# Two-layer transformer block with index-selected attention, gating and per-layer embeddings

A Trainium2 kernel in raw Bass, and a series of changes to it. Each change is traced through the code, then its result is given.

The kernel runs two layers over 256 tokens held as two blocks of 128, with separate programs for the sync, GpSimd, scalar, vector and tensor engines. The four compute engines walk one shared list, `STEPS`, each acting on the step kinds that it has a branch for, while the sync queue streams weight units into `raw` and lent buffers. Each unit is split: the scalar engine copies a high part into `w_hi`, mostly whole units at a time, and the vector engine subtracts it to leave `w_lo`, so that the tensor engine can sum high and low products in PSUM. The eight PSUM tensors are four `proj` banks, two `sc` banks, `tr` and `pv`, and they are reused from chunk to chunk. All order between engines comes from counted semaphores such as `hi_done`, `lo_done`, `h_done` and `unit_used`.

## The inputs

The reference program's inputs, by name, type and shape:

~~~text
x: float32 [1, 256, 1024]
p: float32 [2, 1, 256, 256]
pre_norm_g: float32 [2, 1024]
w_in: float32 [2, 1024, 4420]
w_out: float32 [2, 1024, 1024]
post_norm_g: float32 [2, 1024]
lambda_q1: float32 [2, 64]
lambda_k1: float32 [2, 64]
lambda_q2: float32 [2, 64]
lambda_k2: float32 [2, 64]
subln_g: float32 [2, 128]
w_ple_gate: float32 [2, 1024, 1024]
w_ple_proj: float32 [2, 256, 1024]
ple_norm_g: float32 [2, 1024]
~~~

## The kernel

This version passes the check below. Parts that the changes do not touch are left out, as marked.

~~~python
import math
from contextlib import ExitStack
import concourse.bass as bass
from concourse import mybir
DEPTH, SEQ, D_MODEL, D_PLE = 2, 256, 1024, 256
P = 128
NB = SEQ // P
KT = D_MODEL // P
HEAD = 64
CHUNK = 64
TOPK = min(256, SEQ // 4)
D_HALF = D_MODEL // 2
A_HEADS, B_HEADS, IDX_HEADS = 8, 4, 4
ROT = HEAD // 4
EPS = 1e-6
NEG = -1e30
INADMISSIBLE = -1e38
TAKEN = -3e38
IDX_W = IDX_HEADS * HEAD + HEAD + IDX_HEADS
N = 512
_sizes = [D_HALF, D_HALF, D_HALF, IDX_HEADS * HEAD, HEAD, IDX_HEADS, D_HALF, D_HALF, D_HALF, D_HALF, D_HALF]
_off = [sum(_sizes[:i]) for i in range(len(_sizes))]
COL = dict(QA=_off[0], KA=_off[1], VA=_off[2], IDX=_off[3], GA=_off[6], QB=_off[7], KB=_off[8], VB=_off[9],
           GB=_off[10])
KU = 2
IN_CHUNKS = ["IDX", "QB", "KB", "VB", "QA", "KA", "VA", "GB", "GA"]
UNITS = [("PLE", n, 0, KU, N) for n in range(2)]
for _c in IN_CHUNKS:
    UNITS += [(_c, 0, k, KU, IDX_W if _c == "IDX" else N) for k in range(0, KT, KU)]
WO_K = [4, 6, 0, 2]
for _c in ("WO", "WG"):
    UNITS += [(_c, n, k, KU, N) for n in range(2) for k in (WO_K if _c == "WO" else range(0, KT, KU))]
U = len(UNITS)
FIRST = {}
for _i, _u in enumerate(UNITS):
    FIRST.setdefault(_u[0], _i)
FIRST_OF = {}
for _i, _u in enumerate(UNITS):
    FIRST_OF.setdefault((_u[0], _u[1]), _i)
LAST_OF = {(_u[0], _u[1]): _i for _i, _u in enumerate(UNITS)}
UQ = KT // KU
B0_ORDER = [("PLE", 0), ("PLE", 1)] + [(c, 0) for c in IN_CHUNKS] + [("WO", 0), ("WO", 1), ("WG", 0), ("WG", 1)]
RAW_SLOTS, SLOTS = 5, 10
LENT = range(RAW_SLOTS, RAW_SLOTS + 6)
START = 10
HOLD = 2
LEAD, PACE = 8, 1.75
WARM = 5
UE = KU * N
PLACE = dict(
    lam=15,
    QB=[5, 3],
    KB=[9, 12],
    QA=[25, 29],
    KA=[32, 37],
    S=[12, 15, 18, 34, 42, 43],
    E=[13, 16, 24, 36, 42, 43],
    R=[16, 16, 19, 19, 24, 24, 40, 43, 44, 44, 44, 45],
    PT=[19, 23, 26, 40, 41, 45, 46, 50, 51],
    PV=[20, 25, 28, 42, 52, 52],
# ... lines 61 to 65 left out
S_WITH = {1: 2, 4: 5}
def layer_steps(L):
    out = []
    def mms(chunk, order, side):
        for i, (u, b) in enumerate(order):
            out.append(("mm", FIRST[chunk] + u, b))
            out.extend(side.get(i, ()))
    both = [(u, b) for u in range(UQ) for b in range(NB)]
    one = lambda b, n=UQ: [(u, b) for u in range(n)]
    ple = [(n, b) for n in range(2) for b in range(NB)]
    t8 = lambda src, b: [("t8", src, b, 0), ("t8", src, b, 1)]
    y8 = lambda b, half: [("t8", "y", b, half)]
    if L == 0:
        i0 = FIRST["IDX"]
        out += [("g8",), ("pT", 0), ("wh", 0), ("gb", 0), ("plo",), ("hp", 0), ("wl", 0), ("hr", 0, 0), ("hr", 0, 1),
                ("wh", 1), ("mm", 0, 0), ("mm", 0, 1), ("gb", 1), ("hg", 0, 0), ("hp", 1), ("hg", 0, 1), ("hr", 1, 0),
                ("emb", 0, 0), ("wl", 1), ("tp", 0, 0), ("emb", 0, 1), ("hr", 1, 1), ("ta", 0, 0), ("tp", 0, 1),
                ("wh", i0), ("mm", 1, 0), ("tl", 0, 0), ("hi", i0, 0), ("lo", i0, 0), ("wh", i0 + 1), ("hg", 1, 0),
                ("hi", i0 + 1, 0), ("hg", 1, 1), ("tp", 1, 0), ("ta", 0, 1), ("mm", 1, 1), ("wh", i0 + 2), ("tl", 0, 1)]
        out += [("hi", i0 + 2, 0), ("wh", i0 + 3), ("lo", i0 + 1, 0), ("lo", i0 + 2, 0), ("ta", 1, 0), ("tp", 1, 1),
                ("wl", i0), ("sq", 0), ("tl", 1, 0), ("hi", i0 + 3, 0), ("lo", i0 + 3, 0), ("hi", i0, 1), ("ta", 1, 1),
                ("wl", i0 + 1), ("wh", i0 + 4), ("hi", i0 + 1, 1), ("wl", i0 + 2), ("lo", i0, 1), ("lo", i0 + 1, 1),
                ("tl", 1, 1), ("mm", i0, 0), ("sq", 1), ("mm", i0 + 1, 0), ("wl", i0 + 3), ("mm", i0, 1),
# ... lines 89 to 157 left out
def build(nc, x, p, pre_norm_g, w_in, w_out, post_norm_g, lambda_q1, lambda_k1, lambda_q2, lambda_k2, subln_g,
          w_ple_gate, w_ple_proj, ple_norm_g, rope, out):
    fp32, f32r, bf16 = mybir.dt.float32, mybir.dt.float32r, mybir.dt.bfloat16
    ALU, ACT, AX = mybir.AluOpType, mybir.ActivationFunctionType, mybir.AxisListType
    STEPS, HIGH, LOW = all_steps()
    ctx = ExitStack()
    with ctx:
        def sb(name, shape, dt=fp32):
            return ctx.enter_context(nc.sbuf_tensor(name, shape, dt))
        def sem(name):
            return ctx.enter_context(nc.semaphore(name))
# ... lines 169 to 223 left out
        proj = [ctx.enter_context(nc.psum_tensor(f"proj{i}", [P, N], fp32)) for i in range(4)]
        sc = [ctx.enter_context(nc.psum_tensor(f"sc{i}", [P, N], fp32)) for i in range(2)]
        tr = ctx.enter_context(nc.psum_tensor("tr", [P, N], fp32))
        pv = ctx.enter_context(nc.psum_tensor("pv", [P, N], fp32))
# ... lines 228 to 268 left out
        def raw_turn(g):
            return divmod(g if g < RAW_SLOTS else g - len(LENT), RAW_SLOTS)
        def landing(g, width):
            return (lent[g] if g in LENT else raw[:, raw_turn(g)[1], :])[:, 0:width]
        def landed(g):
            turn, slot = raw_turn(g)
            return (first_in[g - RAW_SLOTS], 16) if g in LENT else (raw_in[slot], 16 * (turn + 1))
        def h_index(L, b, half):
            return 2 * b + half + 1 if L == 0 else 2 * L + 2 + b + 1
        def bank_of(chunk, n, b, L=1):
            if chunk == "PLE":
                return 2 * n + b
            if chunk in ("WO", "WG"):
                return 2 * b + n
            return 2 + b if chunk in ("QB", "GA") else b
        def wait_sum(eng, L, chunk, n, b):
            if b == 0:
                eng.wait_ge(b0_done, L * len(B0_ORDER) + B0_ORDER.index((chunk, n)) + 1)
            else:
                eng.wait_ge(unit_used, L * U + LAST_OF[chunk, n] + 1)
        Z_ORDER = ["QB", "KB", "QA", "KA"]
        def z_view(chunk, b):
            half = Z_ORDER.index(chunk) % 2
            return work[:, b, half * N:(half + 1) * N]
        tr_steps = [s for s in layer_steps(0) if s[0] in ("TI", "T", "PT")]
        TRN = len(tr_steps)
        QK_WHOLE = [("QB", 0), ("QA", 0)]
        QK_SPLIT = [s[1:] for s in tr_steps if s[0] == "T" and s[1:] not in QK_WHOLE]
        def tr_index(L, s):
            return L * TRN + tr_steps.index(s) + 1
        def s_task(i):
            g, r = divmod(i, 6)
            if r < 2:
                return g, 0, list(range(r, 8, 2)), P
            q, odd = divmod(r - 2, 2)
            return g, 1, [4 * q + odd, 4 * q + odd + 2], SEQ
        def pt_task(n):
            if n < 3:
                si = [0, 2, 4][n]
                _, b, maps, keys = s_task(si)
                return 0, b, [(m // 2, kt, si, j * keys + kt * P)
                              for j, m in enumerate(maps) for kt in range(b + 1)]
            if n < 5:
                return 1, 0, [(h, 0, 6 + h % 2, h // 2 * P) for h in range(4 * (n - 3), 4 * (n - 2))]
            q, j = divmod(n - 5, 2)
            return 1, 1, [(4 * q + 2 * j + odd, kt, 8 + 2 * q + odd, j * SEQ + kt * P)
                          for kt in range(2) for odd in range(2)]
        PT_OF_S = {}
# ... lines 317 to 319 left out
        PV_TASKS = [[0], [1], [2], [3, 4], [5, 6], [7, 8]]
        PV_OF_PT = {n: m for m, members in enumerate(PV_TASKS) for n in members}
        PV_GROUP = [(0, 0, [0]), (0, 1, [1, 2]), (1, 0, [3]), (1, 1, [4, 5])]
        def s_bank(i):
            return proj[2 + i % 2] if i // 2 in S_WITH.values() else sc[i % 2]
        def pt_slot(n):
            return kT[:, :, :] if n == 8 else pT[:, n % 3, :, :]
        T8_BASE = dict(h=0, y=4, x=8)
        def t8_index(kind, b, half):
            return T8_BASE[kind] + 2 * b + (1 - half if kind == "y" else half)
        NQ = N // 2
        tail_ssq = ssq[:, 1, 1, :]
        tail_bank = [proj[3], tr]
        def tail_cols(q, tile):
            return tile[:, 1, N + q * NQ:N + (q + 1) * NQ]
        def dots_of(b, odd):
            return [tr, pv][odd][:, 0:2 * P] if b == 0 else sc[odd][:, :]
        block = ctx.enter_context(nc.Block())
        @block.sync
        def _(sp):
            def load_x(b):
                sp.dma_start(resid[:, b, :], x[0, b * P:(b + 1) * P, :]).then_inc(x_in[b], 16)
            sp.dma_start(p_raw[:, :, :], p[0, 0].rearrange("(q j) d -> q j d", j=2)).then_inc(p_in[0], 16)
            for g in range(DEPTH * U):
                L, u = divmod(g, U)
                chunk, n, k0, nk, cols = UNITS[u]
                if chunk == "PLE":
                    src = w_ple_proj[L, :, n * N:(n + 1) * N]
                elif chunk == "WO":
                    src = w_out[L, k0 * P:(k0 + nk) * P, n * N:(n + 1) * N]
                elif chunk == "WG":
                    src = w_ple_gate[L, k0 * P:(k0 + nk) * P, n * N:(n + 1) * N]
                else:
                    src = w_in[L, k0 * P:(k0 + nk) * P, COL[chunk]:COL[chunk] + cols]
                if g > LENT[-1]:
                    sp.wait_ge(lo_done, g - RAW_SLOTS + 1 if raw_turn(g)[0] > 1 else raw_turn(g)[1] + 1)
                sp.dma_start(landing(g, nk * cols).rearrange("p (k n) -> p k n", k=nk),
                             src.rearrange("(k p) n -> p k n", p=P)).then_inc(landed(g)[0], 16)
                if g == 1:
                    load_x(0)
                    load_x(1)
                elif g == 5:
                    sp.dma_start(rot_tab[:, :, :], rope.rearrange("(b p) r -> p b r", p=P)).then_inc(rope_in, 16)
            for i in range(2 * NB):
                b, n = divmod(i, 2)
                sp.wait_ge(x2_done, (DEPTH - 1) * 4 + i + 1)
                sp.dma_start(out[0, b * P:(b + 1) * P, n * N:(n + 1) * N], resid[:, b, n * N:(n + 1) * N])\
                    .then_inc(stored, 16)
            sp.wait_ge(stored, 16 * 2 * NB)
        @block.gpsimd
        def _(pool):
            chain = [0]
            def link(ins):
                chain[0] += 1
                ins.then_inc(pool_chain, 1)
                pool.wait_ge(pool_chain, chain[0])
            def bcast(vec):
                return vec.partition_broadcast(P)
            def load_p(L):
                pool.dma_start(p_raw[:, :, :], p[L, 0].rearrange("(q j) d -> q j d", j=2)).then_inc(p_in[L], 16)
            def load_small(L):
                for i, v in enumerate((lambda_q1, lambda_q2, lambda_k1, lambda_k2)):
                    pool.dma_start(lam_in[:, i, :], bcast(v[L, :])).then_inc(small_in, 16)
                pool.dma_start(g_sub[:, :], bcast(subln_g[L, :])).then_inc(small_in, 16)
            nc.gpsimd.memset(minus_half[:, :], -0.5)
            link(nc.gpsimd.memset(ident[:, :], 0.0))
            nc.gpsimd.affine_select(out=ident[:, :], in_=ident[:, :], compare_op=ALU.not_equal, fill=1.0, base=0,
                                    pattern=[[-1, P]], channel_multiplier=1).then_inc(const_done, 1)
            link(nc.gpsimd.memset(causal[:, :], 0.0))
            nc.gpsimd.memset(causal[0:CHUNK, SEQ - CHUNK:SEQ], NEG).then_inc(const_done, 1)
            rot_user = [None]
            def rope_rows(view, heads, b, done, value):
                if rot_user[0]:
                    pool.wait_ge(*rot_user[0])
                rot_user[0] = (done, value)
                lo_half, hi_half = view[:, :, 0:ROT // 2], view[:, :, ROT // 2:ROT]
                def table(t, cols):
                    return t[:, b:b + 1, cols].to_broadcast([P, heads, cols.stop - cols.start])
# ... lines 398 to 404 left out
            def inv_sqrt(i, L, b):
                pool.wait_ge(var_done[i], L * 2 + b + 1)
                nc.gpsimd.tensor_tensor(rstd[:, i, b:b + 1], var[:, i, b:b + 1], minus_half[:, 0:1],
                                        ALU.pow).then_inc(rstd_done[i], 1)
            for pos, (L, s) in enumerate(STEPS):
                kind = s[0]
                if kind == "mm":
# ... lines 412 to 415 left out
                    if chunk == "IDX":
                        pool.wait_ge(rope_in, 16)
                        pool.wait_ge(idx_out, L * 2 + b + 1)
                        rope_rows(z_idx[:, b, :].rearrange("p (h d) -> p h d", d=HEAD), 6, b, rope_idx,
                                  L * 2 + b + 1)
                    elif chunk in Z_ORDER:
                        pool.wait_ge(z_out, L * 8 + Z_ORDER.index(chunk) * 2 + b + 1)
                        rope_rows(z_view(chunk, b).rearrange("p (h d) -> p h d", d=HEAD), 8, b, rope_z,
                                  L * 8 + Z_ORDER.index(chunk) * 2 + b + 1)
                elif kind == "hv":
                    b = s[1]
                    pool.wait_ge(varh_done, L * 2 + b + 1)
                    nc.gpsimd.tensor_tensor(rstd_h[:, b, :], var_h[:, b, :], minus_half[:, :], ALU.pow)\
                        .then_inc(rstdh_done, 1)
# ... lines 430 to 439 left out
                if kind == "pT" and 0 < s[1] < DEPTH - 1:
                    pool.wait_ge(ptr_done, s[1] + 1)
                    load_p(s[1] + 1)
                if kind == "T" and s[1:] == ("KB", 0) and L == 0:
                    load_small(0)
                    pool.wait_ge(lo_done, LENT[-1] + 1)
                    pool.wait_ge(ptr_done, 1)
                    load_p(1)
                    pool.dma_start(g_ple[:, :], bcast(ple_norm_g[0, :])).then_inc(gple_in, 16)
                    pool.dma_start(g_norm[:, :], bcast(post_norm_g[0, :])).then_inc(gpost_in, 16)
                if kind == "t8" and s[1:] == ("h", 1, 1) and L > 0:
                    pool.wait_ge(h_done, h_index(L, 1, 1))
                    pool.dma_start(g_norm[:, :], bcast(post_norm_g[L, :])).then_inc(gpost_in, 16)
                if kind == "post1" and s[1] == 1 and L + 1 < DEPTH:
                    pool.wait_ge(x1_done, L * 2 + 2)
                    pool.dma_start(g_norm[:, :], bcast(pre_norm_g[L + 1, :])).then_inc(gpre_in[L + 1], 16)
                    load_small(L + 1)
                if kind == "ple1" and s[1] == 1 and s[2] + 1 < DEPTH:
                    pool.wait_ge(x2_done, s[2] * 4 + 4)
                    pool.dma_start(g_ple[:, :], bcast(ple_norm_g[s[2] + 1, :])).then_inc(gple_in, 16)
        @block.scalar
        def _(act):
            def copy(dst, src, scale=1.0):
                return nc.scalar.activation(dst, src, ACT.Copy, scale=scale)
            def square_resid(L, b):
                scratch = gate[:, :, :].rearrange("p a n -> p (a n)") if L == 0 else work[:, b, :]
                nc.scalar.activation(scratch, resid[:, b, :], ACT.Square, scale=D_MODEL ** -0.5,
                                     accum_out=ssq[:, 0, b, 0:1]).then_inc(sq_done[0], 1)
            def emb_copy(L, n, b):
                wait_sum(act, L, "PLE", n, b)
                if L > 0:
                    act.wait_ge(e_done, (L - 1) * 4 + 2 * b + n + 1)
                copy(emb[:, b, n * N:(n + 1) * N], proj[bank_of("PLE", n, b, L)][:, :]).then_inc(ple_out, 1)
            def gate_sigmoid(L, chunk, b):
                if chunk == "GA":
                    act.wait_ge(y_done, L * 2 + b + 1)
                elif L > 0:
                    act.wait_ge(t8_done, (L - 1) * 12 + t8_index("y", b, 0) + 1)
                r = rstd[:, 0, b:b + 1] if L == 0 else 1.0
                nc.scalar.activation(gate[:, b, :], proj[bank_of(chunk, 0, b)][:, :], ACT.Sigmoid, scale=r)\
                    .then_inc(sig_done, 1)
            act.dma_start(g8[:, :], pre_norm_g[0, :].rearrange("(k p) -> k p", p=P)).then_inc(g8_in, 16)
            act.wait_ge(const_done, 2)
            copy(lam_e[:, :], minus_half[:, 0:2])
            for pos, (L, s) in enumerate(STEPS):
                for g in HIGH[pos]:
                    nk, cols = UNITS[g % U][3:]
                    act.wait_ge(*landed(g))
                    if g == 0:
                        copy(w_hi[:, 0, N:UE], landing(0, UE)[:, N:UE]).then_inc(hi_done, 1)
                        continue
                    if g == 1:
                        copy(w_hi[:, 1, 0:N], landing(1, N)).then_inc(half_hi[1], 1)
                        copy(w_hi[:, 1, N:UE], landing(1, UE)[:, N:UE]).then_inc(hi_done, 1)
                        continue
                    if g >= SLOTS:
                        act.wait_ge(unit_used, g - SLOTS + 1)
                    copy(w_hi[:, g % SLOTS, 0:nk * cols], landing(g, nk * cols)).then_inc(hi_done, 1)
                kind = s[0]
                if kind == "mm":
# ... lines 500 to 510 left out
                    if L == 0:
                        act.wait_ge(rstd_done[0], b + 1)
                        r = rstd[:, 0, b:b + 1]
                    if chunk == "IDX":
# ... lines 515 to 529 left out
                elif kind == "pT":
                    m = s[1]
                    act.wait_ge(ptr_done, m + 1)
                    copy(p_hi[:, :, :, :].rearrange("p b k t -> p (b k t)"), (pv if m else sc[1])[:, :])\
                        .then_inc(p_hi_done, 1)
                elif kind == "emb":
                    emb_copy(L, s[1], s[2])
                elif kind == "sq":
                    act.wait_ge(x_in[s[1]], 16)
                    act.wait_ge(gb_done, 2)
                    if s[1] > 0:
# ... lines 541 to 619 left out
                elif kind == "ple0":
                    b, n, M = s[1:]
                    wait_sum(act, M, "WG", n, b)
                    half = work[:, b, n * N:(n + 1) * N]
                    nc.scalar.activation(half, proj[bank_of("WG", n, b)][:, :], ACT.Sigmoid).then_inc(wg_sig, 1)
                elif kind == "psq":
                    b, n, M = s[1:]
# ... lines 627 to 648 left out
        def _(dve):
            chain = [0]
            nc.vector.memset(score[1][:, 0:P], 0.0).then_inc(warm_in, 1)
            def link(ins):
                chain[0] += 1
                ins.then_inc(dve_chain, 1)
                dve.wait_ge(dve_chain, chain[0])
            def lambda_of(L):
                lam_init = 0.8 - 0.6 * math.exp(-0.3 * L)
                dve.wait_ge(small_in, 16 * 5 * (L + 1))
                link(nc.vector.tensor_tensor(lam_in[:, 0:2, :], lam_in[:, 0:2, :], lam_in[:, 2:4, :], ALU.mult))
                nc.vector.tensor_reduce(lam_s[:, :], lam_in[:, 0:2, :], AX.X, ALU.add).then_inc(lam_sum, 1)
                nc.vector.tensor_scalar(g_sub[:, :], g_sub[:, :], 1.0 - lam_init, None, ALU.mult)
                dve.wait_ge(lam_exp, L + 1)
                nc.vector.tensor_scalar(neg_lam[:, :], lam_e[:, 1:2], lam_e[:, 0:1], -lam_init, ALU.subtract, ALU.add)\
                    .then_inc(lam_done, 1)
            def add_eps(i, L, b, parts):
                dve.wait_ge(sq_done[i], parts * (L * 2 + b + 1))
                if parts == 2:
                    nc.vector.tensor_scalar(var[:, i, b:b + 1], ssq[:, i, b, 0:1], ssq[:, i, b, 1:2], EPS, ALU.add,
                                            ALU.add).then_inc(var_done[i], 1)
                else:
                    nc.vector.tensor_scalar(var[:, i, b:b + 1], ssq[:, i, b, 0:1], EPS, None, ALU.add)\
                        .then_inc(var_done[i], 1)
            for pos, (L, s) in enumerate(STEPS):
                for g in LOW[pos]:
                    nk, cols = UNITS[g % U][3:]
                    dve.wait_ge(hi_done, g + 1)
                    if g == 0:
                        dve.wait_ge(half_hi[0], 1)
                    nc.vector.tensor_tensor(w_lo[:, g % SLOTS, 0:nk * cols], landing(g, nk * cols),
                                            w_hi[:, g % SLOTS, 0:nk * cols].bitcast(fp32), ALU.subtract)\
                        .then_inc(lo_done, 1)
                kind = s[0]
                if kind in ("mm", "glu"):
                    chunk, n = UNITS[s[1]][:2] if kind == "mm" else ("GB", 0)
                    b = s[-1]
                    if kind == "mm" and (s[1] != LAST_OF[chunk, n] or chunk not in ("GA", "GB") or (chunk, b) == ("GB", 0)):
                        continue
                    g = int(chunk == "GA")
                    i = L * 4 + 2 * g + b + 1
                    dve.wait_ge(sig_done, i)
                    if L == 0:
                        dve.wait_ge(rstd_done[0], b + 1)
                        nc.vector.scalar_tensor_tensor(gate[:, b, :], proj[bank_of(chunk, n, b)][:, :],
                                                       rstd[:, 0, b:b + 1], gate[:, b, :], ALU.mult, ALU.mult)\
                            .then_inc(glu_done, 1)
                    else:
                        nc.vector.tensor_tensor(gate[:, b, :], proj[bank_of(chunk, n, b)][:, :], gate[:, b, :],
                                                ALU.mult).then_inc(glu_done, 1)
                    dve.wait_ge(glu_done, i)
                    if g == 0:
                        dve.wait_ge(pv_out, L * 4 + b + 1)
                        nc.vector.tensor_tensor(y_mix[0][b], y_mix[0][b],
                                                gate[:, b, :].rearrange("p (j t) -> p j t", j=4), ALU.mult)\
                            .then_inc(y_done, 1)
                    else:
                        dve.wait_ge(rec_done, L * 6 + (2 if b == 0 else 6))
                        heads = gate[:, b, :].rearrange("p (h d) -> p h d", d=HEAD)
                        nc.vector.tensor_tensor(heads, heads,
                                                row_rec[:, 1, b, :].unsqueeze(2).to_broadcast([P, A_HEADS, HEAD]),
                                                ALU.mult).then_inc(gate_done, 1)
                elif kind == "plo" or kind == "pT" and s[1] > 0:
                    m = s[1] if kind == "pT" else 0
                    dve.wait_ge(p_hi_done, m + 1)
                    nc.vector.tensor_tensor(p_lo[:, :, :, :].rearrange("p b k t -> p (b k t)"),
                                            (pv if m else sc[1])[:, :],
                                            p_hi[:, :, :, :].rearrange("p b k t -> p (b k t)").bitcast(fp32),
                                            ALU.subtract).then_inc(p_lo_done, 1)
                elif kind == "g8":
                    dve.wait_ge(g8_tr, 1)
                    nc.vector.tensor_copy(g8T[:, :], sc[0][:, 0:KT]).then_inc(g8_done, 1)
                    dve.wait_ge(*landed(0))
                    nc.vector.tensor_copy(w_hi[:, 0, 0:N], landing(0, N)).then_inc(half_hi[0], 1)
                elif kind == "var":
                    add_eps(0, 0, s[1], 1)
                elif kind == "hg":
                    b, half = s[1:]
                    cols = slice(half * N, (half + 1) * N)
                    dve.wait_ge(x_in[b], 16)
                    dve.wait_ge(gb_done, half + 1)
                    nc.vector.tensor_tensor(work[:, b, cols], resid[:, b, cols], g_pre[half][:, :], ALU.mult)\
                        .then_inc(h_done, 1)
                elif kind == "pre":
                    b, M = s[1:]
                    add_eps(0, M, b, 1)
                    dve.wait_ge(rstd_done[0], M * 2 + b + 1)
                    dve.wait_ge(gpre_in[M], 16)
                    nc.vector.scalar_tensor_tensor(work[:, b, :], resid[:, b, :], rstd[:, 0, b:b + 1], g_norm[:, :],
                                                   ALU.mult, ALU.mult).then_inc(h_done, 1)
                elif kind == "tl":
                    b, half = s[1:]
                    dve.wait_ge(at_hi, t8_index("h", b, half) + 1)
                    cols = act_hi[:, b, 4 * half:4 * half + 4, :].rearrange("p k t -> p (k t)")
                    nc.vector.tensor_tensor(act_lo[:, b, 4 * half:4 * half + 4, :].rearrange("p k t -> p (k t)"),
                                            sc[half][:, :], cols.bitcast(fp32), ALU.subtract).then_inc(at_lo, 1)
                elif kind == "t8":
                    i = t8_index(s[1], s[2], s[3])
                    if s[1] == "y" and s[3] == 0:
# ... lines 748 to 753 left out
                        continue
                    dve.wait_ge(at_hi, L * 12 + i + 1)
                    nc.vector.tensor_tensor(act_lo[:, s[2], 4 * s[3]:4 * s[3] + 4, :].rearrange("p k t -> p (k t)"),
                                            sc[i % 2][:, :],
                                            act_hi[:, s[2], 4 * s[3]:4 * s[3] + 4, :].rearrange("p k t -> p (k t)")
                                            .bitcast(fp32), ALU.subtract).then_inc(at_lo, 1)
                elif kind == "ylo":
                    b = s[1]
                    dve.wait_ge(at_hi, L * 12 + t8_index("y", b, 0) + 1)
                    nc.vector.tensor_tensor(act_lo[:, b, 0:4, :], y_mix[1][b], act_hi[:, b, 0:4, :].bitcast(fp32),
                                            ALU.subtract).then_inc(at_lo, 1)
# ... lines 765 to 865 left out
                elif kind == "post0":
# ... lines 867 to 872 left out
                    nc.vector.tensor_tensor(work[:, b, n * N:(n + 1) * N], proj[bank_of("WO", n, b)][:, :],
                                            g_norm[:, n * N:(n + 1) * N], ALU.mult).then_inc(wo_scaled, 1)
                elif kind == "post1":
                    b = s[1]
                    dve.wait_ge(rstd_done[1], L * 2 + b + 1)
                    dve.wait_ge(wo_scaled, L * 4 + 2 * b + 2)
                    nc.vector.scalar_tensor_tensor(resid[:, b, :], work[:, b, :], rstd[:, 1, b:b + 1], resid[:, b, :],
                                                   ALU.mult, ALU.add).then_inc(x1_done, 1)
                elif kind == "ple0":
                    b, n, M = s[1:]
                    half = work[:, b, n * N:(n + 1) * N]
                    dve.wait_ge(wg_sig, M * 4 + 2 * b + n + 1)
                    nc.vector.tensor_tensor(half, half, emb[:, b, n * N:(n + 1) * N], ALU.mult).then_inc(e_done, 1)
                    dve.wait_ge(e_done, M * 4 + 2 * b + n + 1)
                    dve.wait_ge(gple_in, 16 * (M + 1))
# ... lines 888 to 896 left out
                elif kind == "last":
# ... lines 898 to 900 left out
                    nc.vector.tensor_tensor(e_g[1][:, N + q * NQ:N + (q + 1) * NQ], tail_cols(q, work),
                                            g_ple[:, N + q * NQ:N + (q + 1) * NQ], ALU.mult).then_inc(eg_done, 1)
                    if q == 0:
                        dve.wait_ge(sq_done[2], L * 4 + 5)
                        nc.vector.tensor_scalar(var[:, 2, 1:2], tail_ssq[:, 0:1], tail_ssq[:, 1:2], var[:, 1, 1:2],
                                                ALU.add, ALU.add).then_inc(var_done[2], 1)
                        continue
                    dve.wait_ge(rstd_done[2], L * 2 + 2)
                    dve.wait_ge(eg_done, 2)
                    for n in range(2):
                        cols = slice(n * N, (n + 1) * N)
                        nc.vector.scalar_tensor_tensor(resid[:, 1, cols], e_g[1][:, cols], rstd[:, 2, 1:2],
                                                       resid[:, 1, cols], ALU.mult, ALU.add).then_inc(x2_done, 1)
                elif kind == "ple1":
                    b, M = s[1:]
                    add_eps(2, M, b, 2)
                    dve.wait_ge(rstd_done[2], M * 2 + b + 1)
                    for n in range(2):
                        cols = slice(n * N, (n + 1) * N)
                        nc.vector.scalar_tensor_tensor(resid[:, b, cols], e_g[b][:, cols], rstd[:, 2, b:b + 1],
                                                       resid[:, b, cols], ALU.mult, ALU.add).then_inc(x2_done, 1)
        @block.tensor
        def _(pe):
            def wait_bank(L, chunk, n, b):
                prev = L - 1
                if chunk == "PLE":
                    if L > 0:
                        pe.wait_ge(wg_sig, prev * 4 + (1 if n == 0 else 3) + b)
                elif chunk == "IDX":
                    pe.wait_ge(ple_out, L * 4 + b + 1)
                elif chunk == "QB":
                    pe.wait_ge(ple_out, L * 4 + 2 + b + 1)
                elif chunk == "KB":
                    pe.wait_ge(idx_out, L * 2 + b + 1)
                elif chunk == "VB":
                    pe.wait_ge(z_out, L * 8 + 2 + b + 1)
                elif chunk == "QA":
                    pe.wait_ge(v_out, L * 4 + b + 1)
                elif chunk == "KA":
                    pe.wait_ge(z_out, L * 8 + 4 + b + 1)
                elif chunk == "VA":
                    pe.wait_ge(z_out, L * 8 + 6 + b + 1)
                elif chunk == "GB":
                    pe.wait_ge(v_out, L * 4 + 2 + b + 1)
                elif chunk == "GA":
                    pe.wait_ge(max_done, L * 12 + 12)
                elif chunk == "WO":
                    pe.wait_ge(glu_done, L * 4 + 2 * b + n + 1)
                else:
                    pe.wait_ge(wo_scaled, L * 4 + 2 * b + n + 1)
            def wait_tr(L, s):
                i = tr_index(L, s)
                if i > 1:
                    pe.wait_ge(tr_out, i - 1)
            def opening_bank(u, b):
                chunk, n, k0, nk, cols = UNITS[u]
                return proj[bank_of(chunk, n, b, 0)][:, 0:cols]
            def high_part(u, b):
                chunk, n, k0, nk, cols = UNITS[u]
                pe.wait_ge(hi_done, u + 1)
                pe.wait_ge(at_hi, t8_index("h", b, k0 // 4) + 1)
                for k in range(nk):
                    nc.tensor.matmul(opening_bank(u, b), act_hi[:, b, k0 + k, :], w_hi[:, u, k * cols:(k + 1) * cols],
                                     start=(u == FIRST_OF[chunk, n] and k == 0), stop=False)
            def rest_part(u, b):
                chunk, n, k0, nk, cols = UNITS[u]
                if chunk == "PLE":
                    pe.wait_ge(p_lo_done, 1)
                else:
                    pe.wait_ge(at_lo, t8_index("h", b, k0 // 4) + 1)
                for k in range(nk):
                    nc.tensor.matmul(opening_bank(u, b), (p_lo if chunk == "PLE" else act_lo)[:, b, k0 + k, :],
                                     w_hi[:, u, k * cols:(k + 1) * cols], start=False, stop=False)
# ... lines 974 to 989 left out
            def low_part(u, b, src_hi):
                chunk, n, k0, nk, cols = UNITS[u]
                ps = proj[bank_of(chunk, n, b, 0)][:, 0:cols]
                pe.wait_ge(lo_done, u + 1)
                for k in range(nk):
                    last = nc.tensor.matmul(ps, src_hi[:, b, k0 + k, :], w_lo[:, u, k * cols:(k + 1) * cols],
                                            start=False, stop=(u == LAST_OF[chunk, n] and k == nk - 1))
                return last
            pe.wait_ge(warm_in, 1)
            for i in range(WARM):
                nc.tensor.matmul(sc[0][:, 0:P], score[1][:, 0:P], score[1][:, 0:P], start=True, stop=True)
            pe.wait_ge(const_done, 1)
            for pos, (L, s) in enumerate(STEPS):
                kind = s[0]
                if kind == "mm":
                    u, b = s[1:]
                    g = L * U + u
                    chunk, n, k0, nk, cols = UNITS[u]
# ... lines 1008 to 1022 left out
                    else:
                        src = "y" if chunk == "WO" else "x" if chunk == "WG" else "h"
                        pe.wait_ge(at_lo, L * 12 + t8_index(src, b, k0 // 4) + 1)
                        src_hi, src_lo = act_hi, act_lo
                    if (L, chunk, n, b) == (DEPTH - 1, "WG", 1, 1):
# ... lines 1028 to 1046 left out
                        nc.tensor.matmul(ps, src_hi[:, b, k0 + k, :], lo, start=False, stop=False)
                        last = nc.tensor.matmul(ps, src_lo[:, b, k0 + k, :], hi, start=False, stop=last_k)
                    if b == 1:
                        last.then_inc(unit_used, 1)
                    elif last_k:
                        last.then_inc(b0_done, 1)
                elif kind == "hp":
                    n = s[1]
                    pe.wait_ge(p_hi_done, 1)
                    for k in range(KU):
                        pe.wait_ge(*((half_hi[n], 1) if k == 0 else (hi_done, n + 1)))
                        for b in range(NB):
                            nc.tensor.matmul(opening_bank(n, b), p_hi[:, b, k, :], w_hi[:, n, k * N:(k + 1) * N],
                                             start=(k == 0), stop=False)
                elif kind == "hr":
                    rest_part(s[1], s[2])
                elif kind == "hi":
                    if s[1] == FIRST["IDX"]:
                        wait_bank(0, "IDX", 0, s[2])
                    high_part(s[1], s[2])
                elif kind == "lo":
                    rest_part(s[1], s[2])
                elif kind == "tp":
                    b, half = s[1:]
                    pe.wait_ge(h_done, h_index(0, b, half))
                    if b > 0:
                        pe.wait_ge(at_lo, half + 1)
# ... lines 1074 to 1078 left out
                elif kind == "g8":
                    pe.wait_ge(g8_in, 16)
                    nc.tensor.transpose(sc[0][:, 0:KT], g8[:, :], ident[0:KT, 0:KT]).then_inc(g8_tr, 1)
                elif kind == "gb":
                    half = s[1]
# ... lines 1084 to 1088 left out
                    last.then_inc(gb_done, 1)
                elif kind == "pT":
                    m = s[1]
                    pe.wait_ge(p_in[m], 16)
                    if m > 0:
                        pe.wait_ge(pv_out, m * 4)
                    tokens = (pv if m else sc[1])[:, :].rearrange("p (b k q j) -> p b k q j", b=NB, k=D_PLE // P, j=2)
                    for j in range(2):
                        for k in range(D_PLE // P):
                            last = nc.tensor.transpose(tokens[:, :, k, :, j], p_raw[:, j, k * P:(k + 1) * P],
                                                       ident[:, :])
                    last.then_inc(ptr_done, 1)
                elif kind == "t8":
                    src, b, half = s[1:]
                    i = t8_index(src, b, half)
                    if src == "h":
                        pe.wait_ge(h_done, h_index(L, b, half))
                    elif src == "y":
                        if half:
# ... lines 1108 to 1209 left out
_INS = ["x", "p", "pre_norm_g", "w_in", "w_out", "post_norm_g", "lambda_q1", "lambda_k1", "lambda_q2", "lambda_k2",
        "subln_g", "w_ple_gate", "w_ple_proj", "ple_norm_g"]
def kernel(**inputs):
# ... lines 1213 to 1218 left out
    for name in _INS:
        a = _np.ascontiguousarray(inputs[name])
        arrays[f"in_{name}_dram"] = a
        args.append(nc.dram_tensor(f"in_{name}_dram", a.shape, _mybir.dt.from_np(a.dtype), kind="ExternalInput").ap())
# ... lines 1223 to 1227 left out
    args.append(nc.dram_tensor("rope_dram", table.shape, _mybir.dt.float32, kind="ExternalInput").ap())
    args.append(nc.dram_tensor("out_0_dram", (1, SEQ, D_MODEL), _mybir.dt.float32, kind="ExternalOutput").ap())
# ... lines 1230 to 1233 left out
~~~

## The check

Each version is built for the chip and then run in the instruction-level simulator with its race detector on. The run must end, and the outputs must be finite and agree with the reference within bounds. A version can fail by a data race (a PSUM bank conflict among them), a semaphore race, a deadlock, NaN or inf, wrong values, a read of memory that it has not written, or a refusal by the build. The simulator fills memory that was never written with NaN and refuses most reads of bytes that still belong to an earlier tile.

## Change 1, to the kernel above

~~~diff
--- before.py
+++ after.py
@@ -78,8 +78,8 @@
     if L == 0:
         i0 = FIRST["IDX"]
         out += [("g8",), ("pT", 0), ("wh", 0), ("gb", 0), ("plo",), ("hp", 0), ("wl", 0), ("hr", 0, 0), ("hr", 0, 1),
-                ("wh", 1), ("mm", 0, 0), ("mm", 0, 1), ("gb", 1), ("hg", 0, 0), ("hp", 1), ("hg", 0, 1), ("hr", 1, 0),
-                ("emb", 0, 0), ("wl", 1), ("tp", 0, 0), ("emb", 0, 1), ("hr", 1, 1), ("ta", 0, 0), ("tp", 0, 1),
+                ("wh", 1), ("mm", 0, 0), ("mm", 0, 1), ("gb", 1), ("hg", 0, 0), ("hp", 1), ("hg", 0, 1), ("tp", 0, 0),
+                ("emb", 0, 0), ("wl", 1), ("hr", 1, 0), ("emb", 0, 1), ("hr", 1, 1), ("ta", 0, 0), ("tp", 0, 1),
                 ("wh", i0), ("mm", 1, 0), ("tl", 0, 0), ("hi", i0, 0), ("lo", i0, 0), ("wh", i0 + 1), ("hg", 1, 0),
                 ("hi", i0 + 1, 0), ("hg", 1, 1), ("tp", 1, 0), ("ta", 0, 1), ("mm", 1, 1), ("wh", i0 + 2), ("tl", 0, 1)]
         out += [("hi", i0 + 2, 0), ("wh", i0 + 3), ("lo", i0 + 1, 0), ("lo", i0 + 2, 0), ("ta", 1, 0), ("tp", 1, 1),
@@ -337,9 +337,7 @@
         block = ctx.enter_context(nc.Block())
         @block.sync
         def _(sp):
-            def load_x(b):
-                sp.dma_start(resid[:, b, :], x[0, b * P:(b + 1) * P, :]).then_inc(x_in[b], 16)
-            sp.dma_start(p_raw[:, :, :], p[0, 0].rearrange("(q j) d -> q j d", j=2)).then_inc(p_in[0], 16)
+            sp.dma_start(p_raw[:, :, :], p[0, 0].rearrange("(b p) d -> p b d", p=P)).then_inc(p_in[0], 16)
             for g in range(DEPTH * U):
                 L, u = divmod(g, U)
                 chunk, n, k0, nk, cols = UNITS[u]
@@ -356,8 +354,7 @@
                 sp.dma_start(landing(g, nk * cols).rearrange("p (k n) -> p k n", k=nk),
                              src.rearrange("(k p) n -> p k n", p=P)).then_inc(landed(g)[0], 16)
                 if g == 1:
-                    load_x(0)
-                    load_x(1)
+                    sp.dma_start(resid[:, 1, :], x[0, P:2 * P, :]).then_inc(x_in[1], 16)
                 elif g == 5:
                     sp.dma_start(rot_tab[:, :, :], rope.rearrange("(b p) r -> p b r", p=P)).then_inc(rope_in, 16)
             for i in range(2 * NB):
@@ -376,7 +373,7 @@
             def bcast(vec):
                 return vec.partition_broadcast(P)
             def load_p(L):
-                pool.dma_start(p_raw[:, :, :], p[L, 0].rearrange("(q j) d -> q j d", j=2)).then_inc(p_in[L], 16)
+                pool.dma_start(p_raw[:, :, :], p[L, 0].rearrange("(b p) d -> p b d", p=P)).then_inc(p_in[L], 16)
             def load_small(L):
                 for i, v in enumerate((lambda_q1, lambda_q2, lambda_k1, lambda_k2)):
                     pool.dma_start(lam_in[:, i, :], bcast(v[L, :])).then_inc(small_in, 16)
@@ -481,6 +478,7 @@
             act.dma_start(g8[:, :], pre_norm_g[0, :].rearrange("(k p) -> k p", p=P)).then_inc(g8_in, 16)
             act.wait_ge(const_done, 2)
             copy(lam_e[:, :], minus_half[:, 0:2])
+            act.dma_start(resid[:, 0, :], x[0, 0:P, :]).then_inc(x_in[0], 16)
             for pos, (L, s) in enumerate(STEPS):
                 for g in HIGH[pos]:
                     nk, cols = UNITS[g % U][3:]
@@ -718,17 +716,15 @@
                 elif kind == "g8":
                     dve.wait_ge(g8_tr, 1)
                     nc.vector.tensor_copy(g8T[:, :], sc[0][:, 0:KT]).then_inc(g8_done, 1)
-                    dve.wait_ge(*landed(0))
-                    nc.vector.tensor_copy(w_hi[:, 0, 0:N], landing(0, N)).then_inc(half_hi[0], 1)
                 elif kind == "var":
                     add_eps(0, 0, s[1], 1)
-                elif kind == "hg":
+                elif kind == "nrm":
                     b, half = s[1:]
                     cols = slice(half * N, (half + 1) * N)
-                    dve.wait_ge(x_in[b], 16)
+                    dve.wait_ge(rstd_done[0], b + 1)
                     dve.wait_ge(gb_done, half + 1)
-                    nc.vector.tensor_tensor(work[:, b, cols], resid[:, b, cols], g_pre[half][:, :], ALU.mult)\
-                        .then_inc(h_done, 1)
+                    nc.vector.scalar_tensor_tensor(work[:, b, cols], resid[:, b, cols], rstd[:, 0, b:b + 1],
+                                                   g_pre[half][:, :], ALU.mult, ALU.mult).then_inc(h_done, 1)
                 elif kind == "pre":
                     b, M = s[1:]
                     add_eps(0, M, b, 1)
@@ -927,9 +923,9 @@
                     if L > 0:
                         pe.wait_ge(wg_sig, prev * 4 + (1 if n == 0 else 3) + b)
                 elif chunk == "IDX":
-                    pe.wait_ge(ple_out, L * 4 + b + 1)
+                    pe.wait_ge(ple_out, L * 4 + (2 if L else 0) + b + 1)
                 elif chunk == "QB":
-                    pe.wait_ge(ple_out, L * 4 + 2 + b + 1)
+                    pe.wait_ge(ple_out, L * 4 + (0 if L else 2) + b + 1)
                 elif chunk == "KB":
                     pe.wait_ge(idx_out, L * 2 + b + 1)
                 elif chunk == "VB":
@@ -943,9 +939,11 @@
                 elif chunk == "GB":
                     pe.wait_ge(v_out, L * 4 + 2 + b + 1)
                 elif chunk == "GA":
+                    pe.wait_ge(glu_done, L * 4 + b + 1)
+                elif chunk == "WO" and b == 0:
                     pe.wait_ge(max_done, L * 12 + 12)
                 elif chunk == "WO":
-                    pe.wait_ge(glu_done, L * 4 + 2 * b + n + 1)
+                    pe.wait_ge(glu_done, L * 4 + 2 + n + 1)
                 else:
                     pe.wait_ge(wo_scaled, L * 4 + 2 * b + n + 1)
             def wait_tr(L, s):
@@ -1092,11 +1090,11 @@
                     pe.wait_ge(p_in[m], 16)
                     if m > 0:
                         pe.wait_ge(pv_out, m * 4)
-                    tokens = (pv if m else sc[1])[:, :].rearrange("p (b k q j) -> p b k q j", b=NB, k=D_PLE // P, j=2)
-                    for j in range(2):
+                    for b in range(NB):
                         for k in range(D_PLE // P):
-                            last = nc.tensor.transpose(tokens[:, :, k, :, j], p_raw[:, j, k * P:(k + 1) * P],
-                                                       ident[:, :])
+                            j = b * 2 + k
+                            last = nc.tensor.transpose((pv if m else sc[1])[:, j * P:(j + 1) * P],
+                                                       p_raw[:, b, k * P:(k + 1) * P], ident[:, :])
                     last.then_inc(ptr_done, 1)
                 elif kind == "t8":
                     src, b, half = s[1:]
~~~

The change loads `p_raw` by token block, splits the x loads over two queues, reorders early steps, replaces the `hg` branch with `nrm`, drops a copy into `w_hi`, and alters bank waits. Two things are to be checked: whether `w_hi[:, 0, 0:N]` is written and `half_hi[0]` raised before `hp` needs them, and whether `layer_steps` reaches `nrm` so that `h_done` meets the counts `tp` awaits.

`layer_steps` lists `("g8",)`, `("pT", 0)`, `("wh", 0)`, `("gb", 0)`, `("plo",)`, `("hp", 0)`, `("wl", 0)` in that order. The deleted lines of the `g8` branch wrote `w_hi[:, 0, 0:N]` and ended in `.then_inc(half_hi[0], 1)`. The scalar path under `if g == 0:` copies only columns `N:UE` and raises `hi_done` to 1, so `half_hi[0]` stays at 0.

The tensor engine reaches `hp` with n = 0 and k = 0, waits for `half_hi[0]` at 1 and stops. The vector engine's `LOW` loop passes `dve.wait_ge(hi_done, g + 1)` at g = 0, then stops at `dve.wait_ge(half_hi[0], 1)`. `lo_done` therefore stays at 0. The sync queue stops before unit 11, which needs `lo_done` at 1. The stores need `x2_done` from the stopped vector engine.

The list also still emits `("hg", 0, 0)`, which no vector branch now takes, so `h_done` stays at 0 while `tp` awaits 1. That second fault is met later: `("tp", 0, 0)` stands behind `("hp", 0)` on the tensor engine.

Verdict: it deadlocks.

Result: the version deadlocked.

~~~text
DeadlockException: Deadlock detected!
simulate(): machine quiescent with 60 timeline(s) still parked — deadlock:
  core 0 I-1286: parked on SemWait { wait: SyncWait { sync_type: semaphore, id: 113, ant_name: Some("half_hi0"), wait_mode: sem_ge_imm, wait_value: Some(1), wait_reg: None }, receive_overhead_ns: 7 }
  core 0 I-1288: parked on DeviceAcquire { device: Engine { engine: DVE, component: WAIT_STAGE }, role: OTHER, parts: DeviceParts { mask: 65535, mode: 0 } }
  core 0 I-1290: parked on DeviceAcquire { device: Engine { engine: DVE, component: WAIT_STAGE }, role: OTHER, parts: DeviceParts { mask: 65535, mode: 0 } }
  core 0 I-1292: parked on DeviceAcquire { device: Engine { engine: DVE, component: WAIT_STAGE }, role: OTHER, parts: DeviceParts { mask: 65535, mode: 0 } }
[cut]
~~~

## Change 2, to the kernel above

~~~diff
--- before.py
+++ after.py
@@ -674,8 +674,6 @@
                 for g in LOW[pos]:
                     nk, cols = UNITS[g % U][3:]
                     dve.wait_ge(hi_done, g + 1)
-                    if g == 0:
-                        dve.wait_ge(half_hi[0], 1)
                     nc.vector.tensor_tensor(w_lo[:, g % SLOTS, 0:nk * cols], landing(g, nk * cols),
                                             w_hi[:, g % SLOTS, 0:nk * cols].bitcast(fp32), ALU.subtract)\
                         .then_inc(lo_done, 1)
@@ -688,14 +686,8 @@
                     g = int(chunk == "GA")
                     i = L * 4 + 2 * g + b + 1
                     dve.wait_ge(sig_done, i)
-                    if L == 0:
-                        dve.wait_ge(rstd_done[0], b + 1)
-                        nc.vector.scalar_tensor_tensor(gate[:, b, :], proj[bank_of(chunk, n, b)][:, :],
-                                                       rstd[:, 0, b:b + 1], gate[:, b, :], ALU.mult, ALU.mult)\
-                            .then_inc(glu_done, 1)
-                    else:
-                        nc.vector.tensor_tensor(gate[:, b, :], proj[bank_of(chunk, n, b)][:, :], gate[:, b, :],
-                                                ALU.mult).then_inc(glu_done, 1)
+                    nc.vector.tensor_tensor(gate[:, b, :], proj[bank_of(chunk, n, b)][:, :], gate[:, b, :], ALU.mult)\
+                        .then_inc(glu_done, 1)
                     dve.wait_ge(glu_done, i)
                     if g == 0:
                         dve.wait_ge(pv_out, L * 4 + b + 1)
@@ -718,17 +710,15 @@
                 elif kind == "g8":
                     dve.wait_ge(g8_tr, 1)
                     nc.vector.tensor_copy(g8T[:, :], sc[0][:, 0:KT]).then_inc(g8_done, 1)
-                    dve.wait_ge(*landed(0))
-                    nc.vector.tensor_copy(w_hi[:, 0, 0:N], landing(0, N)).then_inc(half_hi[0], 1)
                 elif kind == "var":
                     add_eps(0, 0, s[1], 1)
-                elif kind == "hg":
+                elif kind == "nrm":
                     b, half = s[1:]
                     cols = slice(half * N, (half + 1) * N)
-                    dve.wait_ge(x_in[b], 16)
+                    dve.wait_ge(rstd_done[0], b + 1)
                     dve.wait_ge(gb_done, half + 1)
-                    nc.vector.tensor_tensor(work[:, b, cols], resid[:, b, cols], g_pre[half][:, :], ALU.mult)\
-                        .then_inc(h_done, 1)
+                    nc.vector.scalar_tensor_tensor(work[:, b, cols], resid[:, b, cols], rstd[:, 0, b:b + 1],
+                                                   g_pre[half][:, :], ALU.mult, ALU.mult).then_inc(h_done, 1)
                 elif kind == "pre":
                     b, M = s[1:]
                     add_eps(0, M, b, 1)
~~~

On the vector engine, the change replaces the `hg` branch with `nrm`, which scales by `rstd`, drops that scale from the gate product, and removes the copy and wait on `half_hi[0]`. Two things are to be checked: whether `layer_steps` reaches `nrm` so that `h_done` meets the counts `tp` awaits, and whether `w_hi[:, 0, 0:N]` is written and `half_hi[0]` raised before `hp` needs them.

`layer_steps` prints `("hg", 0, 0)`, `("hg", 0, 1)`, `("hg", 1, 0)` and `("hg", 1, 1)`, and no printed step is called `nrm`. None of the four now raises `h_done`, while `("tp", 0, 0)` awaits `h_index(0, 0, 0)`, which is 1. This wait cannot be met, but it stands behind `("hp", 0)` and `("wl", 0)` in the list.

Unit 0 is `("PLE", 0, 0, KU, N)`, so `nk * cols` is 1024. The deleted vector copy was what wrote columns 0 to 511 of slot 0. The scalar path under `if g == 0:` writes columns 512 to 1023 and raises `hi_done` to 1. The next unit of slot 0 is unit 10, which waits for `unit_used` at 1.

The tensor engine parks in `hp` on `half_hi[0]`, which nothing printed raises, so `unit_used` stays at 0. The vector engine no longer waits there: at g = 0, `hi_done` at 1 releases the subtraction. It reads `w_hi[:, 0, 0:1024]`, of which 512 columns were never written, before the parked engines can amount to a deadlock.

Verdict: it reads memory that it has not written, or goes out of bounds.

Result: the version read memory that it had not written, or went out of bounds.

~~~text
RuntimeError: Attempt to read data for sbuf tensor w_hi (id: 7) accessed memory that's partially uninitialized
~~~

## Change 3, to the kernel above

~~~diff
--- before.py
+++ after.py
@@ -78,8 +78,8 @@
     if L == 0:
         i0 = FIRST["IDX"]
         out += [("g8",), ("pT", 0), ("wh", 0), ("gb", 0), ("plo",), ("hp", 0), ("wl", 0), ("hr", 0, 0), ("hr", 0, 1),
-                ("wh", 1), ("mm", 0, 0), ("mm", 0, 1), ("gb", 1), ("hg", 0, 0), ("hp", 1), ("hg", 0, 1), ("hr", 1, 0),
-                ("emb", 0, 0), ("wl", 1), ("tp", 0, 0), ("emb", 0, 1), ("hr", 1, 1), ("ta", 0, 0), ("tp", 0, 1),
+                ("wh", 1), ("mm", 0, 0), ("mm", 0, 1), ("gb", 1), ("hg", 0, 0), ("hp", 1), ("hg", 0, 1), ("tp", 0, 0),
+                ("emb", 0, 0), ("wl", 1), ("hr", 1, 0), ("emb", 0, 1), ("hr", 1, 1), ("ta", 0, 0), ("tp", 0, 1),
                 ("wh", i0), ("mm", 1, 0), ("tl", 0, 0), ("hi", i0, 0), ("lo", i0, 0), ("wh", i0 + 1), ("hg", 1, 0),
                 ("hi", i0 + 1, 0), ("hg", 1, 1), ("tp", 1, 0), ("ta", 0, 1), ("mm", 1, 1), ("wh", i0 + 2), ("tl", 0, 1)]
         out += [("hi", i0 + 2, 0), ("wh", i0 + 3), ("lo", i0 + 1, 0), ("lo", i0 + 2, 0), ("ta", 1, 0), ("tp", 1, 1),
@@ -337,9 +337,7 @@
         block = ctx.enter_context(nc.Block())
         @block.sync
         def _(sp):
-            def load_x(b):
-                sp.dma_start(resid[:, b, :], x[0, b * P:(b + 1) * P, :]).then_inc(x_in[b], 16)
-            sp.dma_start(p_raw[:, :, :], p[0, 0].rearrange("(q j) d -> q j d", j=2)).then_inc(p_in[0], 16)
+            sp.dma_start(p_raw[:, :, :], p[0, 0].rearrange("(b p) d -> p b d", p=P)).then_inc(p_in[0], 16)
             for g in range(DEPTH * U):
                 L, u = divmod(g, U)
                 chunk, n, k0, nk, cols = UNITS[u]
@@ -356,8 +354,7 @@
                 sp.dma_start(landing(g, nk * cols).rearrange("p (k n) -> p k n", k=nk),
                              src.rearrange("(k p) n -> p k n", p=P)).then_inc(landed(g)[0], 16)
                 if g == 1:
-                    load_x(0)
-                    load_x(1)
+                    sp.dma_start(resid[:, 1, :], x[0, P:2 * P, :]).then_inc(x_in[1], 16)
                 elif g == 5:
                     sp.dma_start(rot_tab[:, :, :], rope.rearrange("(b p) r -> p b r", p=P)).then_inc(rope_in, 16)
             for i in range(2 * NB):
@@ -376,7 +373,7 @@
             def bcast(vec):
                 return vec.partition_broadcast(P)
             def load_p(L):
-                pool.dma_start(p_raw[:, :, :], p[L, 0].rearrange("(q j) d -> q j d", j=2)).then_inc(p_in[L], 16)
+                pool.dma_start(p_raw[:, :, :], p[L, 0].rearrange("(b p) d -> p b d", p=P)).then_inc(p_in[L], 16)
             def load_small(L):
                 for i, v in enumerate((lambda_q1, lambda_q2, lambda_k1, lambda_k2)):
                     pool.dma_start(lam_in[:, i, :], bcast(v[L, :])).then_inc(small_in, 16)
@@ -481,6 +478,7 @@
             act.dma_start(g8[:, :], pre_norm_g[0, :].rearrange("(k p) -> k p", p=P)).then_inc(g8_in, 16)
             act.wait_ge(const_done, 2)
             copy(lam_e[:, :], minus_half[:, 0:2])
+            act.dma_start(resid[:, 0, :], x[0, 0:P, :]).then_inc(x_in[0], 16)
             for pos, (L, s) in enumerate(STEPS):
                 for g in HIGH[pos]:
                     nk, cols = UNITS[g % U][3:]
@@ -1092,11 +1090,11 @@
                     pe.wait_ge(p_in[m], 16)
                     if m > 0:
                         pe.wait_ge(pv_out, m * 4)
-                    tokens = (pv if m else sc[1])[:, :].rearrange("p (b k q j) -> p b k q j", b=NB, k=D_PLE // P, j=2)
-                    for j in range(2):
+                    for b in range(NB):
                         for k in range(D_PLE // P):
-                            last = nc.tensor.transpose(tokens[:, :, k, :, j], p_raw[:, j, k * P:(k + 1) * P],
-                                                       ident[:, :])
+                            j = b * 2 + k
+                            last = nc.tensor.transpose((pv if m else sc[1])[:, j * P:(j + 1) * P],
+                                                       p_raw[:, b, k * P:(k + 1) * P], ident[:, :])
                     last.then_inc(ptr_done, 1)
                 elif kind == "t8":
                     src, b, half = s[1:]
~~~

The change loads `p_raw` by token block with matching transposes, moves the first x load to the scalar queue, and puts `("tp", 0, 0)` ahead of `("hr", 1, 0)`. Two things are to be checked: whether the transposes leave tokens in the order that `p_hi` and `p_lo` are read in, and whether the moved `tp` gets its `h_done` count without depending on a later tensor step.

Both loaders of `p_raw` now use `"(b p) d -> p b d"`, so partition p of block b holds token 128b + p. The transpose for b and k writes columns `j * P` onward with j = 2b + k, putting token 128b + t at column 256b + 128k + t. The old view `"p (b k q j) -> p b k q j"` put token 128b + 2q + j at 256b + 128k + 2q + j, the same column. The readers flatten `"p b k t -> p (b k t)"`, which has these strides.

`("tp", 0, 0)` awaits `h_done` at 1, raised by `("hg", 0, 0)`. That step needs `gb_done` at 1, from `("gb", 0)` earlier on the tensor engine, and `x_in[0]` at 16. The scalar queue issues that load before its step loop, behind one wait, for `const_done` at 2, which the opening GpSimd instructions raise. The Trainium skill's page "DMA: Bandwidth & Descriptors" says the full 16 means that all data has landed, so changing the queue changes no guarantee.

Before it the vector engine runs `g8`, `plo` and unit 0's subtraction, fed by earlier steps and loads. The delayed `("hr", 1, 0)` still precedes `("mm", 1, 0)`, and its one wait, for `p_lo_done` at 1, was already passed at `("hr", 0, 0)`, so `tp` loses no wait in front of it.

Verdict: it passes the check.

Result: the version passed the check.
